# Rescheduling of the precomputed w_down block sums and of the first up-projection load, with a separate pool for one scratch tile

A Trainium2 kernel in Tile, reviewed for correctness before it was run.

## The reference

~~~python
import jax, jax.numpy as jnp
from jax import lax
import numpy as np
D_MODEL = 1024
BATCH = 1
SEQ = 512
DEPTH = 1
N_ATTN_HEADS = 8
HEAD_DIM = 64
ATTN_WIDTH = N_ATTN_HEADS * HEAD_DIM
CONV_GROUPS = 8
CONV_WIDTH = 512
CONV_K = 3
D_FF = 4 * D_MODEL
PLE_DIM = 256
Q_BLOCK = 128
EPS = 1e-6
SPLIT_SIZES = (ATTN_WIDTH, ATTN_WIDTH, ATTN_WIDTH, CONV_WIDTH, CONV_WIDTH, CONV_WIDTH, D_MODEL, D_MODEL)
SPLIT_POINTS = tuple(int(v) for v in np.cumsum(SPLIT_SIZES)[:-1])
D_IN = sum(SPLIT_SIZES)
kernel_name = 'hybrid_stickbreak_shortconv_block'
def rms_norm(x, g):
    xf = x.astype(jnp.float32)
    var = jnp.mean(xf * xf, axis=-1, keepdims=True)
    return (xf * lax.rsqrt(var + EPS) * g.astype(jnp.float32)).astype(x.dtype)
def stick_breaking_attention(q, k, v):
    b, h, s, dh = q.shape
    nblk = s // Q_BLOCK
    scale = dh ** -0.5
    kf = k.astype(jnp.float32)
    vf = v.astype(jnp.float32)
    q_blocks = q.reshape(b, h, nblk, Q_BLOCK, dh).transpose(2, 0, 1, 3, 4)
    key_pos = jnp.arange(s, dtype=jnp.int32)
    starts = jnp.arange(nblk, dtype=jnp.int32) * Q_BLOCK
    def block(args):
        qb, start = args
        z = jnp.einsum('bhqd,bhkd->bhqk', qb.astype(jnp.float32), kf) * scale
        q_pos = start + jnp.arange(Q_BLOCK, dtype=jnp.int32)
        causal = key_pos[None, :] < q_pos[:, None]
        log_beta = jax.nn.log_sigmoid(z)
        log_keep = jnp.where(causal, log_beta - z, 0.0)
        between = lax.cumsum(log_keep, axis=3, reverse=True) - log_keep
        w = jnp.where(causal, jnp.exp(log_beta + between), 0.0)
        return jnp.einsum('bhqk,bhkd->bhqd', w, vf)
    out = lax.map(block, (q_blocks, starts))
    return out.transpose(1, 2, 0, 3, 4).reshape(b, h, s, dh).astype(q.dtype)
def causal_depthwise_conv(u, w):
    c = u.shape[-1]
    return lax.conv_general_dilated(
        u, w[:, None, :].astype(u.dtype), window_strides=(1,),
        padding=((CONV_K - 1, 0),), dimension_numbers=('NWC', 'WIO', 'NWC'),
        feature_group_count=c)
def setup_inputs(seed: int = 0) -> dict:
    key = jax.random.key(seed)
    ks = jax.random.split(key, 20)
    f32 = jnp.float32
    def nrm(k, shape, fan_in):
        return jax.random.normal(k, shape, f32) * (fan_in ** -0.5)
    def gain(k, shape):
        return jnp.ones(shape, f32) + 0.05 * jax.random.normal(k, shape, f32)
    return {
        'x': jax.random.normal(ks[0], (BATCH, SEQ, D_MODEL), f32),
        'p': jax.random.normal(ks[1], (DEPTH, BATCH, SEQ, PLE_DIM), f32),
        'g_pre_mix': gain(ks[2], (DEPTH, D_MODEL)),
        'w_in': nrm(ks[3], (DEPTH, D_MODEL, D_IN), D_MODEL),
        'b_gate': 0.1 * jax.random.normal(ks[4], (DEPTH, 2 * D_MODEL), f32),
        'w_conv': nrm(ks[5], (DEPTH, CONV_K, CONV_WIDTH), CONV_K),
        'w_attn_out': nrm(ks[6], (DEPTH, ATTN_WIDTH, D_MODEL), ATTN_WIDTH),
        'w_conv_out': nrm(ks[7], (DEPTH, CONV_WIDTH, D_MODEL), CONV_WIDTH),
        'w_o': nrm(ks[8], (DEPTH, D_MODEL, D_MODEL), D_MODEL),
        'g_post_mix': gain(ks[9], (DEPTH, D_MODEL)),
        'g_pre_mlp': gain(ks[10], (DEPTH, D_MODEL)),
        'w_up': nrm(ks[11], (DEPTH, D_MODEL, D_FF), D_MODEL),
        'w_down': nrm(ks[12], (DEPTH, D_FF, D_MODEL), D_FF),
        'g_post_mlp': gain(ks[13], (DEPTH, D_MODEL)),
        'g_ple': gain(ks[14], (DEPTH, D_MODEL)),
        'w_ple_gate': nrm(ks[15], (DEPTH, D_MODEL, D_MODEL), D_MODEL),
        'w_ple_proj': nrm(ks[16], (DEPTH, PLE_DIM, D_MODEL), PLE_DIM),
    }
def reference(x, p, g_pre_mix, w_in, b_gate, w_conv, w_attn_out, w_conv_out, w_o,
              g_post_mix, g_pre_mlp, w_up, w_down, g_post_mlp, g_ple, w_ple_gate, w_ple_proj):
    bsz, seq, _ = x.shape
    for i in range(DEPTH):
        h = rms_norm(x, g_pre_mix[i])
        proj = h @ w_in[i]
        q, k, v, cb, cc, cu, ga, gc = jnp.split(proj, SPLIT_POINTS, axis=-1)
        def heads(t):
            return t.reshape(bsz, seq, N_ATTN_HEADS, HEAD_DIM).transpose(0, 2, 1, 3)
        o = stick_breaking_attention(heads(q), heads(k), heads(v))
        o = o.transpose(0, 2, 1, 3).reshape(bsz, seq, ATTN_WIDTH)
        y_attn = o @ w_attn_out[i]
        y_conv = (cb * causal_depthwise_conv(cc * cu, w_conv[i])) @ w_conv_out[i]
        gates = jax.nn.sigmoid(jnp.concatenate([ga, gc], axis=-1) + b_gate[i])
        gate_attn, gate_conv = jnp.split(gates, 2, axis=-1)
        mixed = (gate_attn * y_attn + gate_conv * y_conv) @ w_o[i]
        x = x + rms_norm(mixed, g_post_mix[i])
        h = rms_norm(x, g_pre_mlp[i])
        f = jnp.square(jax.nn.relu(h @ w_up[i])) @ w_down[i]
        x = x + rms_norm(f, g_post_mlp[i])
        ple_gate = jax.nn.sigmoid(rms_norm(x, g_ple[i]) @ w_ple_gate[i])
        x = x + ple_gate * (p[i] @ w_ple_proj[i])
    return x
_drawn_inputs = setup_inputs
def setup_inputs(seed=0):
    import zlib
    import numpy as np
    out = dict(_drawn_inputs(seed))
    spreads = {}
    factors = {'g_ple': 23.681}
    for name, (base, spread) in spreads.items():
        noise = np.random.default_rng([zlib.crc32(name.encode()), seed]).standard_normal(out[name].shape)
        drawn = base * np.exp(spread * noise) if base else spread * noise
        out[name] = __import__('jax').numpy.asarray(drawn.astype(out[name].dtype))
    for name, factor in factors.items():
        out[name] = (out[name] * factor).astype(out[name].dtype)
    return out
~~~

## The kernel before

This version passed the check below.

~~~python
from contextlib import ExitStack
import concourse.bass as bass
import concourse.tile as tile
from concourse import mybir
from concourse.masks import make_identity
from concourse._compat import with_exitstack
F32 = mybir.dt.float32
F32R = mybir.dt.float32r
BF16 = mybir.dt.bfloat16
AF = mybir.ActivationFunctionType
ALU = mybir.AluOpType
PE = mybir.EngineType.PE
SP = mybir.EngineType.SP
P = 128
S = 512
D = 1024
NT = S // P
NK = D // P
H = 8
DH = 64
FF = 4096
NJ = FF // P // 2
LATE = 150
EPS = 1e-6
CUTS = [[slice(0, 512), slice(512, 1024)]] * 3 + [[slice(0, 512), slice(512, 768), slice(768, 1024)]]
BLK = {3: (0, 512), 2: (512, 384), 0: (896, 128), 1: (1024, 256)}
WBLK = {0: (0, 512), 1: (512, 384), 3: (896, 128), 2: (1024, 256)}
@with_exitstack
def hybrid_block(ctx, tc, x, p, g_pre_mix, w_in, b_gate, w_conv, w_attn_out, w_conv_out, w_o,
                 g_post_mix, g_pre_mlp, w_up, w_down, g_post_mlp, g_ple, w_ple_gate, w_ple_proj, out):
    nc = tc.nc
    ctx.enter_context(tc.manual_schedule(engines={PE, SP}))
    x = x[0]
    out = out[0]
    p = p[0]
    w_in, w_conv, w_attn_out, w_conv_out = w_in[0], w_conv[0], w_attn_out[0], w_conv_out[0]
    w_o, w_up, w_down, w_pg, w_pp = w_o[0], w_up[0], w_down[0], w_ple_gate[0], w_ple_proj[0]
    big = ctx.enter_context(tc.tile_pool(name="big", bufs=16))
    wts = ctx.enter_context(tc.tile_pool(name="wts", bufs=13))
    raws = ctx.enter_context(tc.tile_pool(name="raws", bufs=4))
    tmp = ctx.enter_context(tc.tile_pool(name="tmp", bufs=7))
    gbp = ctx.enter_context(tc.tile_pool(name="gbp", bufs=2))
    one = ctx.enter_context(tc.tile_pool(name="one", bufs=1))
    sml = ctx.enter_context(tc.tile_pool(name="sml", bufs=8))
    psp = ctx.enter_context(tc.tile_pool(name="psp", bufs=8, space=bass.MemoryType.PSUM))
    sums = ctx.enter_context(tc.tile_pool(name="sums", bufs=1, space=bass.MemoryType.DRAM))
    def bigt(shape, dt=F32R, name="big"):
        return big.tile(shape, dt, tag="big", name=name)
    def bank():
        return psp.tile([P, 512], F32, tag="ps", name="ps")
    def tm(dt=F32):
        return tmp.tile([P, 512], dt, tag="tmp", name="tmp")
    def split(hi, lo, src):
        nc.scalar.copy(hi, src)
        nc.vector.tensor_tensor(lo, src, hi.bitcast(F32), op=ALU.subtract)
    def weights(loads, shape):
        raw = raws.tile(shape, F32, tag="raw", name="raw")
        for sel, src in loads(raw):
            nc.sync.dma_start(sel, src)
        lo = wts.tile(shape, F32R, tag="w", name="wlo")
        hi = wts.tile(shape, F32R, tag="w", name="whi")
        half = shape[1] // 2
        for sl in (slice(0, half), slice(half, 2 * half)):
            split(hi[:, sl], lo[:, sl], raw[:, sl])
        return hi, lo
    def w4(dt=F32):
        return wts.tile([P, 2, 512], dt, tag="w", name="w4")
    def wcols(w, c0):
        src = w[:, c0:c0 + P].rearrange("(k p) m -> p k m", p=P)
        return weights(lambda t: [(t, src)], [P, NK, P])
    def wrow(w, k):
        return weights(lambda t: [(t, w[k * P:(k + 1) * P, :])], [P, D])
    def mm3(ps, lh, ll, rh, rl, start, stop, onto=False):
        nc.tensor.matmul(ps, lh, rh, start=start, stop=False, skip_group_check=onto)
        nc.tensor.matmul(ps, lh, rl, start=False, stop=False, skip_group_check=onto)
        nc.tensor.matmul(ps, ll, rh, start=False, stop=stop, skip_group_check=onto)
    def proj(w, xs, nk=NK, k0=0):
        ps = bank()
        for k in range(nk):
            xh, xl = xs(k)
            mm3(ps, w[0][:, k0 + k], w[1][:, k0 + k], xh, xl, k == 0, k == nk - 1)
        return ps
    ident = one.tile([P, P], F32, name="ident")
    make_identity(nc, ident)
    mhalf = one.tile([P, 1], F32, name="mhalf")
    nc.gpsimd.memset(mhalf, -0.5)
    junk = one.tile([P, D], BF16, name="junk")
    cols = one.tile([P, 28], F32, name="cols")
    gcol = one.tile([P, NK], F32, name="gcol")
    def gain(g):
        t = gbp.tile([P, D], F32, tag="gb", name="gb")
        nc.sync.dma_start(t, g.broadcast_to([P, D]))
        return t
    def rstd_of(parts):
        ss = []
        for a in parts:
            s = sml.tile([P, 1], F32, tag="ss", name="ss")
            nc.scalar.activation(junk[:, 0:a.shape[-1]], a, AF.Square, scale=1.0 / 32.0, accum_out=s)
            ss.append(s)
        m = sml.tile([P, 1], F32, tag="ms", name="ms")
        if len(ss) == 1:
            nc.vector.tensor_scalar(m, ss[0], EPS, None, op0=ALU.add)
        else:
            nc.vector.scalar_tensor_tensor(m, ss[0], EPS, ss[1], op0=ALU.add, op1=ALU.add)
        r = sml.tile([P, 1], F32, tag="rs", name="rs")
        nc.gpsimd.tensor_tensor(r, m, mhalf, op=ALU.pow)
        return r
    def transposed2(dst, hn, t):
        tok = slice(t * P, (t + 1) * P)
        for g in range(2):
            ps = bank()
            for i in range(4):
                nc.tensor.transpose(ps[:, i * P:(i + 1) * P], hn[g][:, i * P:(i + 1) * P], ident)
            split(dst[0][g][:, :, tok], dst[1][g][:, :, tok], ps.rearrange("p (a b) -> p a b", b=P))
    def hpair(name):
        return ([bigt([P, 4, S], name=name + "h") for _ in range(2)],
                [bigt([P, 4, S], name=name + "l") for _ in range(2)])
    def mov(hp):
        return lambda k: (hp[0][k // 4][:, k % 4, :], hp[1][k // 4][:, k % 4, :])
    xin = [bigt([P, 2, D], F32, "xin") for _ in range(2)]
    vr = [bigt([P, 4, 512], F32, "vr") for _ in range(2)]
    vw = ([bigt([P, 4, 512], name="vh") for _ in range(2)], [bigt([P, 4, 512], name="vl") for _ in range(2)])
    def load_x(t):
        nc.sync.dma_start(xin[t // 2][:, t % 2, :], x[t * P:(t + 1) * P, :])
    def load_v(i):
        nc.sync.dma_start(vr[i // 2][:, 2 * (i % 2):2 * (i % 2) + 2, :],
                          w_in[i * 256:(i + 1) * 256, 1024:1536].rearrange("(k p) m -> p k m", p=P))
    def split_v(i):
        split(vw[0][i // 4][:, i % 4], vw[1][i // 4][:, i % 4], vr[i // 4][:, i % 4])
    load_x(0)
    grow = one.tile([8, P], F32, name="grow")
    nc.sync.dma_start(grow, g_pre_mix.rearrange("o (a b) -> (o a) b", b=P))
    load_x(1)
    for i in range(4):
        load_v(i)
    load_x(2)
    load_x(3)
    crow = one.tile([28, P], F32, name="crow")
    nc.sync.dma_start(crow[0:16, :], b_gate.rearrange("o (a b) -> (o a) b", b=P))
    nc.sync.dma_start(crow[16:28, :], w_conv.rearrange("o (a b) -> (o a) b", b=P))
    nc.scalar.activation(cols[:, 0:1], mhalf, AF.Sigmoid)
    warm = bank()
    def warmup(n):
        for _ in range(n):
            nc.tensor.transpose(warm[:, 0:P], ident, ident)
    h1 = hpair("h1")
    v2 = [bigt([P, 2, H, P], name="v2") for _ in range(2)]
    def head_scale(t, r):
        xt = xin[t // 2][:, t % 2, :]
        for hf in range(2):
            cs = slice(hf * 512, (hf + 1) * 512)
            done = nc.vector.tensor_scalar(xt[:, cs], xt[:, cs], r, None, op0=ALU.mult)
        return done
    def head_turn(t):
        xt = xin[t // 2][:, t % 2, :]
        ps = []
        for g in range(2):
            ps.append(bank())
            for i in range(4):
                k = 4 * g + i
                nc.tensor.transpose(ps[g][:, i * P:(i + 1) * P], xt[:, k * P:(k + 1) * P], ident)
        return ps
    def head_split(t, ps, ks):
        tok = slice(t * P, (t + 1) * P)
        for k in ks:
            g, i = k // 4, k % 4
            hi, lo = h1[0][g][:, i, tok], h1[1][g][:, i, tok]
            pk = ps[g][:, i * P:(i + 1) * P]
            nc.scalar.activation(hi, pk, AF.Copy, scale=gcol[:, k:k + 1])
            nc.vector.scalar_tensor_tensor(lo, pk, gcol[:, k:k + 1], hi.bitcast(F32), op0=ALU.mult, op1=ALU.subtract)
    def v_mm(t, ps, k):
        tok = slice(t * P, (t + 1) * P)
        mm3(ps, h1[0][k // 4][:, k % 4, tok], h1[1][k // 4][:, k % 4, tok],
            vw[0][k // 4][:, k % 4, :], vw[1][k // 4][:, k % 4, :], k == 0, k == NK - 1)
    def v_out(t, ps):
        split(v2[t // 2][:, t % 2, :, 0:DH], v2[t // 2][:, t % 2, :, DH:P], ps.rearrange("p (h d) -> p h d", d=DH))
    warmup(14)
    pc = bank()
    nc.tensor.transpose(pc[:, 0:8], grow, ident[0:8, 0:8])
    warmup(8)
    xs = [xin[t // 2][:, t % 2, :] for t in range(NT)]
    rs = {0: rstd_of([xs[0]])}
    nc.scalar.copy(gcol, pc[:, 0:8])
    scaled = head_scale(0, rs[0])
    with tc.issue_after(scaled.ins):
        rs[1] = rstd_of([xs[1]])
    ps0 = head_turn(0)
    head_split(0, ps0, range(0, 4))
    split_v(0)
    head_scale(1, rs[1])
    vps = [bank(), bank()]
    v_mm(0, vps[0], 0)
    ps1 = head_turn(1)
    split_v(1)
    head_split(1, ps1, range(0, 2))
    head_split(0, ps0, range(4, 6))
    head_split(1, ps1, range(2, 4))
    v_mm(0, vps[0], 1)
    for k in range(2):
        v_mm(1, vps[1], k)
    for k in range(2, NK):
        split_v(k)
        if k == 2:
            head_split(1, ps1, range(4, 6))
        if k == 3:
            for t in range(2):
                head_split(t, [ps0, ps1][t], range(6, 8))
        if k == 4:
            rs[2] = rstd_of([xs[2]])
            head_scale(2, rs[2])
        if k == 6:
            ps2 = head_turn(2)
        if k == 7:
            head_split(2, ps2, range(8))
            rs[3] = rstd_of([xs[3]])
            head_scale(3, rs[3])
        for t in range(2):
            v_mm(t, vps[t], k)
    for t in range(2):
        v_out(t, vps[t])
    for t in range(2, NT):
        ps = bank()
        for k in range(NK):
            if t == 2 and k == 4:
                head_split(3, head_turn(3), range(8))
            v_mm(t, ps, k)
        v_out(t, ps)
    pc = bank()
    nc.tensor.transpose(pc[:, 0:28], crow, ident[0:28, 0:28])
    nc.scalar.copy(cols, pc[:, 0:28])
    hx = mov(h1)
    wd = w_down.rearrange("(h j p) n -> j h p n", h=2, p=P)
    wsum = [sums.tile([P, 4, 2, 512], F32, name=f"wsum{i}") for i in range(NJ // 2)]
    unsaved = []
    def save_sums():
        while unsaved:
            dst, src = unsaved.pop(0)
            nc.sync.dma_start(dst, src)
    made = iter(range(NJ))
    def make_sums(eng=None):
        eng = eng or nc.gpsimd
        save_sums()
        j = next(made)
        q = []
        for h in range(2):
            t = w4()
            nc.sync.dma_start(t, wd[j][h].rearrange("p (c n) -> p c n", c=2))
            q += [t[:, 0], t[:, 1]]
        dst = wsum[j // 2][:, :, j % 2, :]
        o = [w4(), w4()]
        t1, t2, t3, t4 = (o[i // 2][:, i % 2] for i in range(4))
        for r, x_, y_ in ((t1, q[1], q[0]), (t2, q[3], t1), (t3, q[3], q[1]), (t4, q[2], t2)):
            eng.tensor_tensor(r, x_, y_, op=ALU.subtract)
        unsaved.extend([(dst[:, 0:2], o[0]), (dst[:, 2:4], o[1])])
    def proj_q(j):
        a, b = st = [bigt([P, 3, S], name="st") for _ in range(2)]
        ps = proj(wcols(w_in, j * P), hx)
        nc.scalar.copy(a[0:64, 0], ps[0:64])
        nc.vector.tensor_tensor(a[64:128, 0], ps[0:64], a[0:64, 0].bitcast(F32), op=ALU.subtract)
        nc.scalar.copy(b[64:128, 0], ps[64:128])
        nc.vector.tensor_tensor(b[0:64, 0], ps[64:128], b[64:128, 0].bitcast(F32), op=ALU.subtract)
        return st
    def proj_k(j, st):
        ps = proj(wcols(w_in, 512 + j * P), hx)
        for s_, r, o in ((st[0], slice(0, 64), slice(64, 128)), (st[1], slice(64, 128), slice(0, 64))):
            for d in (r, o):
                nc.scalar.copy(s_[d, 1], ps[r])
                nc.vector.tensor_tensor(s_[d, 2], ps[r], s_[r, 1].bitcast(F32), op=ALU.subtract)
    def scores(st):
        beta = bigt([P, 1280], F32, "beta")
        keep = bigt([P, 1280], F32, "keep")
        for group in ((3,), (2, 0), (1,)):
            ps = bank()
            base = BLK[group[0]][0]
            for qb in group:
                c0, n = BLK[qb]
                c0 -= base
                lhs = st[:, 0, qb * P:(qb + 1) * P]
                nc.tensor.matmul(ps[:, c0:c0 + n], lhs, st[:, 1, 0:n], start=True, stop=False)
                nc.tensor.matmul(ps[:, c0:c0 + n], lhs, st[:, 2, 0:n], start=False, stop=True)
            n = sum(BLK[qb][1] for qb in group)
            nc.scalar.activation(beta[:, base:base + n], ps[:, 0:n], AF.Sigmoid, scale=0.125)
            nc.scalar.activation(keep[:, base:base + n], ps[:, 0:n], AF.Sigmoid, scale=-0.125)
        for qb in (3, 2, 0, 1):
            c0, n = BLK[qb]
            dg = slice(c0 + n - P, c0 + n)
            for t_, fill in ((beta, 0.0), (keep, 1.0)):
                nc.gpsimd.affine_select(t_[:, dg], t_[:, dg], pattern=[[-1, P]], compare_op=ALU.is_gt,
                                        fill=fill, base=0, channel_multiplier=1)
            kr = keep[:, c0:c0 + n][:, ::-1]
            nc.vector.tensor_tensor_scan(kr, kr, kr, 1.0, op0=ALU.mult, op1=ALU.bypass)
            nc.vector.tensor_tensor(beta[:, c0:c0 + n - 1], beta[:, c0:c0 + n - 1], keep[:, c0 + 1:c0 + n],
                                    op=ALU.mult)
        return beta
    def wtrans(w):
        wh = bigt([P, 1280], name="wth")
        wl = bigt([P, 1280], name="wtl")
        for group in ((0,), (1, 3), (2,)):
            ps = bank()
            base = WBLK[group[0]][0]
            n = 0
            for kb in group:
                c0 = WBLK[kb][0] - base
                for qb in range(kb, NT):
                    o = BLK[qb][0] + kb * P
                    nc.tensor.transpose(ps[:, c0 + (qb - kb) * P:c0 + (qb - kb + 1) * P], w[:, o:o + P], ident)
                n += WBLK[kb][1]
            split(wh[:, base:base + n], wl[:, base:base + n], ps[:, 0:n])
        return wh, wl
    oy_h = [bigt([P, 4, S], name="oyh") for _ in range(2)]
    oy_l = [bigt([P, 4, S], name="oyl") for _ in range(2)]
    def av(h, wt, of):
        ps = bank()
        for kb in range(NT):
            c0, n = WBLK[kb]
            lhs = v2[kb // 2][:, kb % 2, h, :]
            for i in range(2):
                nc.tensor.matmul(ps[:, kb * P:S], lhs, wt[i][:, c0:c0 + n], start=(kb == 0 and i == 0),
                                 stop=(kb == NT - 1 and i == 1))
        r, o = (slice(0, 64), slice(64, 128)) if h % 2 == 0 else (slice(64, 128), slice(0, 64))
        sh = tm()
        nc.scalar.copy(sh[r], ps[o])
        nc.vector.tensor_tensor(of[r], ps[r], sh[r], op=ALU.add)
        if h % 2 == 1:
            split(oy_h[0][:, h // 2], oy_l[0][:, h // 2], of)
    def conv_c(c):
        ps = proj(wcols(w_in, 2048 + c * P), hx)
        ct = tm()
        nc.scalar.copy(ct, ps)
        return ct
    def conv_u(c, ct):
        ps = proj(wcols(w_in, 2560 + c * P), hx)
        nc.vector.tensor_tensor(ct, ct, ps, op=ALU.mult)
        y = tm()
        wc = [cols[:, 16 + i * 4 + c:17 + i * 4 + c] for i in range(3)]
        nc.vector.tensor_scalar(y, ct, wc[2], None, op0=ALU.mult)
        for i, d in ((1, 1), (0, 2)):
            nc.vector.scalar_tensor_tensor(y[:, d:S], ct[:, 0:S - d], wc[i], y[:, d:S], op0=ALU.mult, op1=ALU.add)
        return y
    def conv_b(c, y):
        ps = proj(wcols(w_in, 1536 + c * P), hx)
        nc.vector.tensor_tensor(y, ps, y, op=ALU.mult)
        split(oy_h[1][:, c], oy_l[1][:, c], y)
    def gate(j, which):
        ps = proj(wcols(w_in, 3072 + 1024 * which + j * P), hx)
        sg = tm()
        nc.scalar.activation(sg, ps, AF.Sigmoid, bias=cols[:, 8 * which + j:8 * which + j + 1])
        return sg
    with tc.high_priority(-LATE):
        make_sums(nc.vector)
    st = proj_q(0)
    with tc.high_priority(-LATE):
        make_sums(nc.vector)
    proj_k(0, st)
    ct = conv_c(0)
    sg = [None, None]
    for j in range(4):
        wa = scores(st[0])
        wb = scores(st[1])
        y = conv_u(j, ct)
        conv_b(j, y)
        ta = wtrans(wa)
        if j < 3:
            st = proj_q(j + 1)
        else:
            sg[0] = gate(0, 0)
        tb = wtrans(wb)
        if j < 3:
            proj_k(j + 1, st)
        else:
            sg[1] = gate(0, 1)
        of = tm()
        with tc.high_priority(-LATE):
            make_sums(nc.vector)
        av(2 * j, ta, of)
        av(2 * j + 1, tb, of)
        if j < 3:
            ct = conv_c(j + 1)
    m_h = [bigt([P, 4, S], name="mh") for _ in range(2)]
    m_l = [bigt([P, 4, S], name="ml") for _ in range(2)]
    xr = [bigt([P, 2, D], F32, "xr") for _ in range(2)]
    pf = bigt([P, NT, 256], F32, "pf")
    pt = bigt([P, 4, S], name="pt")
    wpl = bigt([P, 2, D], name="wpl")
    wph = bigt([P, 2, D], name="wph")
    wpr = bigt([P, 2, D], F32, "wpr")
    def oyc(part):
        return lambda k: (oy_h[part][:, k, :], oy_l[part][:, k, :])
    for j in range(NK):
        if j > 1:
            make_sums()
        sa, sc = sg if j == 0 else (next_gate if j == 1 else gate(j, 0), gate(j, 1))
        def two(t, j=j):
            return [(t[:, 4 * i:4 * i + 4], w[:, j * P:(j + 1) * P].rearrange("(k p) m -> p k m", p=P))
                    for i, w in ((1, w_conv_out), (0, w_attn_out))]
        wo2 = weights(two, [P, NK, P])
        save_sums()
        py = proj(wo2, oyc(1), 4, 4)
        nc.vector.tensor_tensor(sc, sc, py, op=ALU.mult)
        if j == 0:
            next_gate = gate(1, 0)
        py = proj(wo2, oyc(0), 4, 0)
        nc.vector.tensor_tensor(sa, sa, py, op=ALU.mult)
        nc.vector.tensor_tensor(sa, sa, sc, op=ALU.add)
        split(m_h[j // 4][:, j % 4], m_l[j // 4][:, j % 4], sa)
        if j == 3:
            for t in range(NT):
                nc.sync.dma_start(xr[t // 2][:, t % 2, :], x[t * P:(t + 1) * P, :])
        if j == 6:
            nc.sync.dma_start(pf, p[0].rearrange("(t p) d -> p t d", p=P))
            nc.sync.dma_start(wpr, w_pp.rearrange("(k p) m -> p k m", p=P))
            split(wph, wpl, wpr)
        if j == 7:
            for kk in range(2):
                ps = bank()
                for t in range(NT):
                    nc.tensor.transpose(ps[:, t * P:(t + 1) * P], pf[:, t, kk * P:(kk + 1) * P], ident)
                split(pt[:, kk], pt[:, 2 + kk], ps)
    def rows(nk, stat, w, tail, chain):
        acc = {}
        held = {}
        for k in range(nk):
            if nk == NK and k == 0:
                make_sums()
            if nk == NK and k == 3:
                save_sums()
            wk = wrow(w, k)
            if k >= nk - tail:
                held[k] = wk
                continue
            sh, sl = stat(k)
            for t in range(NT):
                tok = slice(t * P, (t + 1) * P)
                for hf in range(2):
                    if k == 0:
                        acc[t, hf] = bank()
                    cs = slice(hf * 512, (hf + 1) * 512)
                    mm3(acc[t, hf], sh[:, tok], sl[:, tok], wk[0][:, cs], wk[1][:, cs], k == 0, False)
        for t in range(NT):
            tok = slice(t * P, (t + 1) * P)
            for hf in range(2):
                cs = slice(hf * 512, (hf + 1) * 512)
                for k in range(nk - tail, nk):
                    sh, sl = stat(k)
                    wk = held[k]
                    mm3(acc[t, hf], sh[:, tok], sl[:, tok], wk[0][:, cs], wk[1][:, cs], False, k == nk - 1)
            chain(t, [acc[t, 0], acc[t, 1]])
    def residual1(xt, c, gpost, gnext):
        r = rstd_of([c])
        nc.vector.scalar_tensor_tensor(c, c, r, gpost, op0=ALU.mult, op1=ALU.mult)
        nc.vector.tensor_tensor(xt, xt, c, op=ALU.add)
        r2 = rstd_of([xt])
        nc.vector.scalar_tensor_tensor(c, xt, r2, gnext, op0=ALU.mult, op1=ALU.mult)
        return [c[:, 0:512], c[:, 512:1024]]
    def residual(xt, accs, gpost, gnext):
        r = rstd_of(accs)
        for hf in range(2):
            cs = slice(hf * 512, (hf + 1) * 512)
            y = tm()
            nc.vector.scalar_tensor_tensor(y, accs[hf], r, gpost[:, cs], op0=ALU.mult, op1=ALU.mult)
            nc.vector.tensor_tensor(xt[:, cs], xt[:, cs], y, op=ALU.add)
        r2 = rstd_of([xt])
        hn = []
        for hf in range(2):
            cs = slice(hf * 512, (hf + 1) * 512)
            y = tm()
            nc.vector.scalar_tensor_tensor(y, xt[:, cs], r2, gnext[:, cs], op0=ALU.mult, op1=ALU.mult)
            hn.append(y)
        return hn
    gpm = gain(g_post_mix)
    gml = gain(g_pre_mlp)
    hn1 = {}
    h2 = hpair("h2")
    hf = [bigt([P, 2, 4, 256], F32, "hf") for _ in range(2)]
    x1s = [sums.tile([P, 2, D], F32, name=f"x1s{i}") for i in range(2)]
    pps = [sums.tile([P, 2, D], F32, name=f"pps{i}") for i in range(2)]
    def turn2(t):
        tok = slice(t * P, (t + 1) * P)
        for g in range(2):
            ps = bank()
            for i in range(4):
                nc.tensor.transpose(ps[:, i * P:(i + 1) * P], hn1[t][g][:, i * P:(i + 1) * P], ident)
            p3 = ps.rearrange("p (a b) -> p a b", b=P)
            split(h2[0][g][:, :, tok], h2[1][g][:, :, tok], p3)
            nc.scalar.copy(hf[t // 2][:, g, :, (t % 2) * P:(t % 2 + 1) * P], p3)
    def chain1(t, accs):
        hn1[t] = residual(xr[t // 2][:, t % 2, :], accs, gpm, gml)
        if t % 2 == 1:
            nc.scalar.dma_start(x1s[t // 2], xr[t // 2])
        if t > 1:
            turn2(t - 2)
    rows(NK, lambda k: (m_h[k // 4][:, k % 4], m_l[k // 4][:, k % 4]), w_o, 4, chain1)
    make_sums()
    pp = [bigt([P, 2, D], F32, "pp") for _ in range(2)]
    for t in range(NT):
        tok = slice(t * P, (t + 1) * P)
        for h_ in range(2):
            cs = slice(h_ * 512, (h_ + 1) * 512)
            ps = bank()
            for kk in range(2):
                mm3(ps, pt[:, kk, tok], pt[:, 2 + kk, tok], wph[:, kk, cs], wpl[:, kk, cs], kk == 0, kk == 1)
            nc.scalar.copy(pp[t // 2][:, t % 2, cs], ps)
            if (t, h_) == (1, 0):
                turn2(2)
        if t % 2 == 1:
            nc.scalar.dma_start(pps[t // 2], pp[t // 2])
    af = [bigt([P, 4, S], F32, "af") for _ in range(8)]
    def relu2(c, ps):
        r = tm()
        nc.scalar.activation(r, ps, AF.Relu)
        nc.vector.scalar_tensor_tensor(af[c // 4][:, c % 4], ps, 0.0, r, op0=ALU.max, op1=ALU.mult)
    hm = mov(h2)
    FIRST = 2
    wu, ups = {}, {}
    for half in range(2):
        ns = slice(half * 256, (half + 1) * 256)
        for c in (0, NJ):
            if half == 0:
                wu[c] = wcols(w_up, c * P)
                ups[c] = bank()
            for k in range(NK):
                xh, xl = hm(k)
                mm3(ups[c][:, ns], wu[c][0][:, k], wu[c][1][:, k], xh[:, ns], xl[:, ns], k == 0, k == NK - 1)
            if half == 0 and c == 0:
                turn2(3)
            if half == 1:
                relu2(c, ups[c])
    f11, f21, f12, f22 = hf[0][:, 0], hf[0][:, 1], hf[1][:, 0], hf[1][:, 1]
    nc.vector.tensor_tensor(f11, f12, f11, op=ALU.subtract)
    nc.vector.tensor_tensor(f12, f22, f12, op=ALU.subtract)
    nc.vector.tensor_tensor(f22, f22, f11, op=ALU.subtract)
    nc.vector.tensor_tensor(f21, f21, f22, op=ALU.subtract)
    rt = {}
    for n, f in ((6, f22), (7, f12), (4, f21)):
        both = bigt([P, 2, 4, 256], name="tb")
        rt[n] = both[:, 0], both[:, 1]
        split(*rt[n], f)
    for n, r, c in ((1, 0, 0), (2, 1, 0), (3, 1, 1), (5, 0, 1)):
        cs = slice(c * 256, (c + 1) * 256)
        rt[n] = h2[0][r][:, :, cs], h2[1][r][:, :, cs]
    def quarter(m, n, g):
        return af[g + 4 * n][:, :, m * 256:(m + 1) * 256]
    up_s, up_ps, ct = {}, {}, {}
    def up_load(c):
        r = []
        for h in range(2):
            raw = raws.tile([P, NK, P], F32, tag="raw", name="raw")
            nc.sync.dma_start(raw, w_up[:, (c + h * NJ) * P:(c + h * NJ + 1) * P].rearrange("(k p) m -> p k m", p=P))
            r.append(raw)
        a11, a12, a21, a22 = r[0][:, 0:4], r[0][:, 4:8], r[1][:, 0:4], r[1][:, 4:8]
        def both(lo_n, hi_n, src):
            lo, hi = (wts.tile([P, NK, P], F32R, tag="w", name="us") for _ in range(2))
            split(hi, lo, src)
            up_s[c, lo_n] = hi[:, 0:4], lo[:, 0:4]
            up_s[c, hi_n] = hi[:, 4:8], lo[:, 4:8]
        both(1, 2, r[0])
        s1 = tm().rearrange("p (k m) -> p k m", m=P)
        nc.vector.tensor_tensor(s1, a21, a22, op=ALU.add)
        nc.vector.tensor_tensor(a21, a11, a21, op=ALU.subtract)
        nc.vector.tensor_tensor(a11, s1, a11, op=ALU.subtract)
        nc.vector.tensor_tensor(a12, a12, a11, op=ALU.subtract)
        both(6, 3, r[0])
        both(7, 4, r[1])
        one_ = wts.tile([P, 2, 4, P], F32R, tag="w", name="us1")
        split(one_[:, 0], one_[:, 1], s1)
        up_s[c, 5] = one_[:, 0], one_[:, 1]
    def up_mm(c, n):
        onto = n in (6, 5, 3, 4)
        key = {6: 1, 5: 1, 3: 1, 4: 7}.get(n, n)
        if not onto:
            up_ps[c, n] = bank()
        ps = up_ps[c, key][:, 0:256]
        sh, sl = up_s[c, n]
        th, tl = rt[n]
        for k in range(4):
            mm3(ps, sh[:, k], sl[:, k], th[:, k], tl[:, k], k == 0 and not onto, k == 3, onto)
        if n == 1:
            ct[c] = [tm(), tm()]
            nc.scalar.copy(ct[c][0][:, 0:256], ps)
        c11, c12, c21, c22 = (ct[c][i // 2][:, 256 * (i % 2):256 * (i % 2) + 256] for i in range(4))
        if n == 2:
            nc.vector.tensor_tensor(c11, ps, c11, op=ALU.add)
        elif n == 6:
            nc.scalar.copy(c21, ps)
        elif n == 7:
            nc.scalar.copy(c22, ps)
        elif n == 5:
            nc.vector.tensor_tensor(c22, ps, c22, op=ALU.add)
        elif n == 4:
            nc.vector.tensor_tensor(c21, ps, c21, op=ALU.add)
        elif n == 3:
            nc.scalar.copy(c12, ps)
            for h in range(2):
                nc.scalar.activation(ct[c][h], ct[c][h], AF.Relu)
                nc.scalar.activation(af[c // 4 + 4 * h][:, c % 4], ct[c][h], AF.Square)
            if c % 4 == 3:
                g = c // 4
                nc.vector.tensor_tensor(quarter(1, 0, g), quarter(1, 0, g), quarter(1, 1, g), op=ALU.add)
    for c in range(1, FIRST):
        for h in range(2):
            relu2(c + h * NJ, proj(wcols(w_up, (c + h * NJ) * P), hm))
    split(*rt[5], f11)
    order = sorted((7 * c + 2 * i, c, n) for c in range(FIRST, NJ) for i, n in enumerate((1, 2, 6, 7, 5, 4, 3)))
    up_load(FIRST)
    for _, c, n in order:
        if n == 6 and c + 1 < NJ:
            up_load(c + 1)
            if c in (4, 8):
                make_sums(nc.vector)
            if c in (6, 10):
                save_sums()
        up_mm(c, n)
    gpl = gain(g_post_mlp)
    gle = gain(g_ple)
    NI = NJ // 2
    ORDER = (1, 2, 6, 7, 5, 3, 4)
    LEFT = {1: (0, 0), 2: (0, 1), 6: (0, 0), 7: (0, 0), 5: (1, 0), 3: (0, 1), 4: (1, 1)}
    RIGHT = {1: (0, 0), 2: (1, 0), 3: (1, 1)}
    MADE = {5: 0, 6: 1, 7: 2, 4: 3}
    tiles, stat = {}, {}
    def load_t(n, i):
        raw = raws.tile([P, 2, 512], F32, tag="raw", name="raw")
        if n in RIGHT:
            r, c = RIGHT[n]
            r0 = r * FF // 2 + i * 2 * P
            src = w_down[r0:r0 + 2 * P, c * 512:(c + 1) * 512].rearrange("(k p) n -> p k n", p=P)
        else:
            src = wsum[i][:, MADE[n]]
        nc.sync.dma_start(raw, src)
        lo, hi = w4(F32R), w4(F32R)
        split(hi, lo, raw)
        for u in range(2):
            tiles[n, 2 * i + u] = hi[:, u], lo[:, u]
    def load_s(n, g):
        if (n, g) == (1, 0):
            hi, lo = (wts.tile([P, 4, 256], F32R, tag="w", name="s0") for _ in range(2))
        else:
            both = bigt([P, 2, 4, 256], name="sb")
            hi, lo = both[:, 0], both[:, 1]
        split(hi, lo, quarter(*LEFT[n], g))
        for v in range(4):
            stat[n, 4 * g + v] = hi[:, v], lo[:, v]
        a11, a12 = quarter(0, 0, g), quarter(0, 1, g)
        if n == 1:
            nc.vector.tensor_tensor(a11, quarter(1, 0, g), a11, op=ALU.subtract)
        elif n == 2:
            nc.vector.tensor_tensor(a12, a12, a11, op=ALU.subtract)
        elif n == 6:
            nc.vector.tensor_tensor(a11, quarter(1, 1, g), a11, op=ALU.subtract)
    back = {}
    xr2 = lambda t: back['x', t // 2][:, t % 2, :]
    def reload(name, src):
        for i in range(2):
            back[name, i] = bigt([P, 2, D], F32, name)
            nc.sync.dma_start(back[name, i], src[i])
    cx = {}
    hn2 = {}
    h3 = []
    acc = {}
    def chain2(t):
        hn2[t] = residual1(xr2(t), cx[t].rearrange("p a b -> p (a b)"), gpl, gle)
    def done(n, t):
        ps = acc[n, t]
        if n == 1:
            cx[t] = w4()
            cx[t + 2] = w4()
            nc.scalar.copy(cx[t][:, 0], ps)
        elif n == 2:
            nc.vector.tensor_tensor(cx[t][:, 0], ps, cx[t][:, 0], op=ALU.add)
        elif n == 6:
            nc.scalar.copy(cx[t + 2][:, 0], ps)
        elif n == 5:
            nc.scalar.copy(cx[t + 2][:, 1], ps)
            nc.scalar.copy(cx[t][:, 1], ps)
            nc.vector.tensor_tensor(cx[t + 2][:, 1], acc[7, t], cx[t + 2][:, 1], op=ALU.add)
        elif n == 3:
            nc.vector.tensor_tensor(cx[t][:, 1], ps, cx[t][:, 1], op=ALU.add)
        elif n == 4:
            nc.vector.tensor_tensor(cx[t + 2][:, 0], ps, cx[t + 2][:, 0], op=ALU.add)
    pgw = {}
    def load_pg(k):
        wl, wh = bigt([P, 2, D], name="pgl"), bigt([P, 2, D], name="pgh")
        for kk in range(2):
            pgw[k + kk] = (wh[:, kk], wl[:, kk])
            raw = raws.tile([P, D], F32, tag="raw", name="raw")
            nc.sync.dma_start(raw, w_pg[(k + kk) * P:(k + kk + 1) * P, :])
            split(wh[:, kk], wl[:, kk], raw)
    def turn(t):
        if not h3:
            h3.extend(hpair("h3"))
        transposed2(h3, hn2[t], t)
    plan_t = [(n, i) for n in ORDER for i in range(NI)]
    plan_s = [(n, g) for n in ORDER for g in range(4)]
    AFTER = {(7, 0): lambda: reload('x', x1s), (4, 6): lambda: reload('p', pps), (3, 7): lambda: chain2(0), (4, 1): lambda: chain2(1), (4, 2): lambda: load_pg(0),
             (4, 4): lambda: load_pg(2), (4, 5): lambda: turn(0)}
    nt = ns = 0
    for n, i in plan_t:
        while ns < min(len(plan_s), plan_s.index((n, i // 2)) + 3):
            load_s(*plan_s[ns])
            ns += 1
        while nt < min(len(plan_t), plan_t.index((n, i)) + 4):
            load_t(*plan_t[nt])
            nt += 1
        for t in range(2):
            if i == 0:
                acc[n, t] = acc[{6: 1, 5: 6, 4: 7}[n], t] if n in (6, 5, 4) else bank()
            ts = slice(t * P, (t + 1) * P)
            for j in (2 * i, 2 * i + 1):
                sh, sl = stat[n, j]
                th, tl = tiles[n, j]
                mm3(acc[n, t], sh[:, ts], sl[:, ts], th, tl, j == 0 and n in (1, 2, 7, 3),
                    j == NJ - 1, n in (6, 5, 4))
            if i == NI - 1:
                done(n, t)
        if (n, i) in AFTER:
            AFTER[n, i]()
    turn(1)
    for t in range(2, NT):
        chain2(t)
        for k in range(2 * t, 2 * t + 2):
            pgw[k] = wrow(w_pg, k)
    def gated(t, cs, ps):
        n = cs.stop - cs.start
        sg = tm()[:, 0:n]
        nc.scalar.activation(sg, ps, AF.Sigmoid)
        nc.vector.tensor_tensor(sg, sg, back['p', t // 2][:, t % 2, cs], op=ALU.mult)
        nc.vector.tensor_tensor(sg, sg, xr2(t)[:, cs], op=ALU.add)
        nc.sync.dma_start(out[t * P:(t + 1) * P, cs], sg)
    def pg_mm(ps, t, cs, k):
        tok = slice(t * P, (t + 1) * P)
        mm3(ps, h3[0][k // 4][:, k % 4, tok], h3[1][k // 4][:, k % 4, tok],
            pgw[k][0][:, cs], pgw[k][1][:, cs], k == 0, k == NK - 1)
    top = [(t, cs, bank()) for t in range(2) for cs in CUTS[0]]
    for half in range(2):
        for t in range(2):
            for k in range(4 * half, 4 * half + 4):
                for t_, cs, ps in top[2 * t:2 * t + 2]:
                    pg_mm(ps, t, cs, k)
            if (half, t) == (1, 1):
                turn(2)
            if (half, t) == (1, 0):
                for args in top[:2]:
                    gated(*args)
    turn(3)
    for args in top[2:]:
        gated(*args)
    for t in range(2, NT):
        for cs in CUTS[t]:
            ps = bank()[:, 0:cs.stop - cs.start]
            for k in range(NK):
                pg_mm(ps, t, cs, k)
            gated(t, cs, ps)
_INS = ['x', 'p', 'g_pre_mix', 'w_in', 'b_gate', 'w_conv', 'w_attn_out', 'w_conv_out', 'w_o', 'g_post_mix',
        'g_pre_mlp', 'w_up', 'w_down', 'g_post_mlp', 'g_ple', 'w_ple_gate', 'w_ple_proj']
_OUTS = [((1, 512, 1024), 'float32')]
def kernel(**inputs):
    import numpy as _np
    import concourse.bacc as _bacc
    import concourse.tile as _tile
    from concourse import mybir as _mybir
    from concourse.bass_utils import run_bass_kernel_spmd as _run
    nc = _bacc.Bacc("TRN2", target_bir_lowering=False, num_devices=1, dynamic_dma_scratch_size=1024)
    arrays, args = {}, []
    for name in _INS:
        a = _np.ascontiguousarray(inputs[name])
        arrays[f"in_{name}_dram"] = a
        args.append(nc.dram_tensor(f"in_{name}_dram", a.shape, _mybir.dt.from_np(a.dtype), kind="ExternalInput").ap())
    for i, (shape, dtype) in enumerate(_OUTS):
        dt = _mybir.dt.from_np(_np.dtype(dtype))
        args.append(nc.dram_tensor(f"out_{i}_dram", shape, dt, kind="ExternalOutput").ap())
    with _tile.TileContext(nc) as tc:
        hybrid_block(tc, *args)
    r = _run(nc, [arrays], core_ids=[0])
    got = tuple(r.results[0][f"out_{i}_dram"] for i in range(len(_OUTS)))
    return got[0]
~~~

## The change

The change moves all sixteen `make_sums` steps, which build the w_down block differences and park them in the `wsum` DRAM tiles, ahead of the up-projection, so that the vector engine no longer does that work inside the up loop. The gate loop takes one more step (`j > 0`) and `rows` takes two (`k in (0, 2)`), each followed by its store at `k in (1, 3)`. The first `up_load` is issued before the last plain up-projections so that its weights are ready earlier. The scratch `s1` gets its own two-slot pool, and `tmp` gives up two slots to pay for it.

~~~diff
--- before.py
+++ after.py
@@ -37,9 +37,10 @@
     w_o, w_up, w_down, w_pg, w_pp = w_o[0], w_up[0], w_down[0], w_ple_gate[0], w_ple_proj[0]
     big = ctx.enter_context(tc.tile_pool(name="big", bufs=16))
     wts = ctx.enter_context(tc.tile_pool(name="wts", bufs=13))
     raws = ctx.enter_context(tc.tile_pool(name="raws", bufs=4))
-    tmp = ctx.enter_context(tc.tile_pool(name="tmp", bufs=7))
+    tmp = ctx.enter_context(tc.tile_pool(name="tmp", bufs=5))
+    s1p = ctx.enter_context(tc.tile_pool(name="s1p", bufs=2))
     gbp = ctx.enter_context(tc.tile_pool(name="gbp", bufs=2))
     one = ctx.enter_context(tc.tile_pool(name="one", bufs=1))
     sml = ctx.enter_context(tc.tile_pool(name="sml", bufs=8))
     psp = ctx.enter_context(tc.tile_pool(name="psp", bufs=8, space=bass.MemoryType.PSUM))
@@ -386,9 +387,9 @@
     wpr = bigt([P, 2, D], F32, "wpr")
     def oyc(part):
         return lambda k: (oy_h[part][:, k, :], oy_l[part][:, k, :])
     for j in range(NK):
-        if j > 1:
+        if j > 0:
             make_sums()
         sa, sc = sg if j == 0 else (next_gate if j == 1 else gate(j, 0), gate(j, 1))
         def two(t, j=j):
             return [(t[:, 4 * i:4 * i + 4], w[:, j * P:(j + 1) * P].rearrange("(k p) m -> p k m", p=P))
@@ -419,11 +420,11 @@
     def rows(nk, stat, w, tail, chain):
         acc = {}
         held = {}
         for k in range(nk):
-            if nk == NK and k == 0:
+            if k in (0, 2):
                 make_sums()
-            if nk == NK and k == 3:
+            if k in (1, 3):
                 save_sums()
             wk = wrow(w, k)
             if k >= nk - tail:
                 held[k] = wk
@@ -553,9 +554,9 @@
             split(hi, lo, src)
             up_s[c, lo_n] = hi[:, 0:4], lo[:, 0:4]
             up_s[c, hi_n] = hi[:, 4:8], lo[:, 4:8]
         both(1, 2, r[0])
-        s1 = tm().rearrange("p (k m) -> p k m", m=P)
+        s1 = s1p.tile([P, 4, P], F32, tag="s1", name="s1")
         nc.vector.tensor_tensor(s1, a21, a22, op=ALU.add)
         nc.vector.tensor_tensor(a21, a11, a21, op=ALU.subtract)
         nc.vector.tensor_tensor(a11, s1, a11, op=ALU.subtract)
         nc.vector.tensor_tensor(a12, a12, a11, op=ALU.subtract)
@@ -595,21 +596,17 @@
                 nc.scalar.activation(af[c // 4 + 4 * h][:, c % 4], ct[c][h], AF.Square)
             if c % 4 == 3:
                 g = c // 4
                 nc.vector.tensor_tensor(quarter(1, 0, g), quarter(1, 0, g), quarter(1, 1, g), op=ALU.add)
+    up_load(FIRST)
     for c in range(1, FIRST):
         for h in range(2):
             relu2(c + h * NJ, proj(wcols(w_up, (c + h * NJ) * P), hm))
     split(*rt[5], f11)
     order = sorted((7 * c + 2 * i, c, n) for c in range(FIRST, NJ) for i, n in enumerate((1, 2, 6, 7, 5, 4, 3)))
-    up_load(FIRST)
     for _, c, n in order:
         if n == 6 and c + 1 < NJ:
             up_load(c + 1)
-            if c in (4, 8):
-                make_sums(nc.vector)
-            if c in (6, 10):
-                save_sums()
         up_mm(c, n)
     gpl = gain(g_post_mlp)
     gle = gain(g_ple)
     NI = NJ // 2
~~~

## The check

The check is the build for the chip, then a run in the instruction-level simulator with its race detector on. The run must end, and the outputs must be finite and agree with the reference within bounds. The ways it can end:

A. it passes
B. a data race: two accesses to the same memory (SBUF, PSUM or DRAM) that nothing orders, a PSUM bank conflict among them
C. a semaphore race: a wait that different increments can meet, or an increment or clear that is not ordered with a wait and can change what the wait sees
D. deadlock or hang: instructions wait on each other for ever, whether the build finds the cycle, the simulator stops, or the run times out
E. NaN or inf turns up in an output or on the way
F. wrong values: finite, but they differ from the reference by more than the check allows
G. a read of memory that was never written or still holds another tile's data, or an access out of bounds
H. the build refuses the kernel: no space, an operand or instruction that the hardware rules do not allow, or a check of the builder such as low-precision accumulation
I. the chip stops the program with an error

## The review, before the run

**Sums: production count.** `made = iter(range(NJ))` allows 16 steps.
- Two steps come before the head loop (indices 0 and 1) and four inside it (2 to 5).
- `if j > 0` gives seven (6 to 12), and `k in (0, 2)` gives two (13 and 14).
- The unchanged `make_sums()` after `rows(...)` gives index 15.

The total is 16, so `next(made)` neither runs out nor falls short.

**Sums: store count.** This is the place that deserves the least trust. `make_sums` does not store its own result. It ends in `unsaved.extend(...)`, and the DMA is issued only by a later `save_sums()`.
- The remaining callers are the start of the next `make_sums`, the gate loop after `wo2`, and `rows` at `k in (1, 3)`.
- Index 13 is stored at k=1 and index 14 at k=3.
- Index 15 is made after `rows` returns. The old code flushed the step in that position through the `make_sums(nc.vector)` at c=4, and flushed its own last step at c=10. The change deletes all of those calls.
- No `save_sums()` follows, so two entries stay in the Python list and their DMAs are never emitted.

The lost destination is `wsum[15 // 2][:, :, 15 % 2, :]`, that is `wsum[7][:, :, 1, :]`, for all four sums. It is read: `load_t(n, 7)` for n in 6, 7, 5, 4 takes `src = wsum[i][:, MADE[n]]`, which has shape [P, 2, 512] and includes index 1. No dependency can order a read after a write that does not exist.

The first such read is the `load_t(6, 7)` DMA. It brings never-written DRAM into `raw`. The simulator fills such memory with NaN, so by the code `split` and the matmuls for j=15 would carry NaN into `acc`, then `cx`, then the output, if nothing stops the run before that. The cause is an uninitialised read, and the symptom may be reported as NaN. Zero-filled DRAM would instead give wrong values.

**tmp with 5 slots.** The tight spot is `chain1(2)`.
- `hn1[0]` and `hn1[1]` hold 4 slots. The `y` tiles pass through the fifth, and then `hn[0]` of t=2 takes it.
- `hn[1]` must wait for `hn1[0]`, whose last readers are the `turn2(0)` transposes, later in the code.
- Those transposes need only `hn1[0]` and the banks freed from `acc[0, *]`. PE reaches them without `hn[1]`, and DVE is not manually scheduled. The wait resolves, and t=3 repeats the pattern.
- In the up loop, column c spans positions 7c to 7c+12 and c+2 starts at 7c+14. At most two `ct` pairs are live, which is 4 slots.
- The head loop's end needs `sg` twice, `of` and `sh`, which is 4.

**s1p.** Two 2 KiB slots replace two 2 KiB `tmp` slots, so SBUF use is unchanged. `s1` keeps its shape [P, 4, P].

**Early `up_load(FIRST)`.** It takes 7 of the 13 `wts` slots. The `wu` tiles (4) are freed by earlier PE work, and each following `wcols` takes 2. Two columns make 11, so it fits. `raws` rotates through 4 slots freed by splits. The `rt[5]` split still follows the matmuls that read the old `h2`.

**Steady `up_load`.** Two tiles from c-1, five from c and seven new ones make 14 against 13. The last, `one_`, waits for `up_mm(c-1, 3)`, which does not need it. The passing version had the same wait.

**SP order in `rows`.** The store at k=1 waits on gpsimd work fed by loads already issued on SP, so there is no cycle. The source tiles of the lost store are released after their gpsimd writes.

**PSUM.** Bank allocation and the start/stop flags are untouched.

Chances: A 3%, B 1%, C 1%, D 4%, E 36%, F 5%, G 48%, H 2%, I 0%.

Forecast: G

## The result

The version produced NaN or inf.

~~~text
NonfiniteError: wsum7_420 has 65536 nan elements, 50%
~~~

## The repair

A later version passed the same check. Against the failing version:

~~~diff
--- before.py
+++ after.py
@@ -598,6 +598,7 @@
                 g = c // 4
                 nc.vector.tensor_tensor(quarter(1, 0, g), quarter(1, 0, g), quarter(1, 1, g), op=ALU.add)
     up_load(FIRST)
+    save_sums()
     for c in range(1, FIRST):
         for h in range(2):
             relu2(c + h * NJ, proj(wcols(w_up, (c + h * NJ) * P), hm))
~~~

## Why

**The fault.** `make_sums` does not store what it computes. It ends in `unsaved.extend([(dst[:, 0:2], o[0]), (dst[:, 2:4], o[1])])`. The DMA is issued only when a later `save_sums()` runs, either on its own or as the opening call of the next `make_sums`.

**The count after the change.**
- Indices 0 to 5 come from the two calls before the head loop and the four inside it.
- Indices 6 to 12 come from the gate loop under `if j > 0:`.
- Indices 13 and 14 come from `rows` under `if k in (0, 2):`. They are flushed under `if k in (1, 3):`.
- Index 15 comes from the `make_sums()` after the `rows` call.

That is 16 steps, so `made` is used up exactly. Index 15 leaves two entries in `unsaved`, and no `save_sums()` follows. The old code still had flushes after that place: the `make_sums(nc.vector)` at c of 4 or 8 opens with one, and `if c in (6, 10):` calls one. The change deleted all of these, so the last two DMAs are never emitted.

**The message.** The lost destination is `wsum[7][:, :, 1, :]`. `load_t(n, 7)` for n in 6, 7, 5 and 4 reads `src = wsum[i][:, MADE[n]]`, of shape [128, 2, 512], which is 131072 elements. Index 0 was stored with step 14. Index 1 was not, and it is 128 × 512 = 65536 elements, exactly half. The tool says `wsum7_420 has 65536 nan elements, 50%`. The whole tile has 524288 elements, half of which would be 262144. The figure therefore fits one such read and not the whole tile. The NaN is the simulator's fill of memory that was never written.

**The repair.** It adds one line, `save_sums()`, after `up_load(FIRST)`. At that place the list holds exactly the two entries of step 15. The call emits both stores ahead of every `load_t` in code order, so the write exists and can be ordered before the reads. This cures the fault: the missing data now reaches `wsum7`. It does not merely hide the NaN.

**What is not part of the fault.** The repair leaves `tmp` at 5 slots, the new `s1p` pool, the early `up_load(FIRST)`, `if j > 0:` and the new `k` tests as they were, and that version passes. Those lines were not at fault in themselves. The new tests make two more steps early, so with the later calls deleted the `make_sums()` after `rows` makes the last step.

**What is not settled.** The message does not say which of the four reads was reported. SP is under `manual_schedule` and n=6 comes before the other three in `ORDER`, so `load_t(6, 7)` is the likely one. Placing the flush directly after the last `make_sums()` should also work by the code, but it was not run.

## On a chip

Yes, it would do harm: by the code, the store is never emitted, so the loads would fetch whatever the DRAM tile happened to hold, and block 15 of four of the seven products would use it. Nothing shown says what that memory holds on a chip, so wrong finite values are as possible as NaN.

## The review in hindsight

The review found the cause. It counted 16 productions against the remaining flushes, saw that "two entries stay in the Python list and their DMAs are never emitted", and named `wsum[7][:, :, 1, :]`, index 1, as the part that is read unwritten.

It then chose G, giving E 36% against 48%. Its sentence "The cause is an uninitialised read, and the symptom may be reported as NaN" was true in both halves. What went wrong is the weight between them: the failure was classed by cause, while this run was classed by what the tool reported, which was NaN. The review had itself said that never-written memory is filled with NaN. Here such memory, in the DRAM tile `wsum7`, is read as a float32 value. That points to E.

The path it traced for the NaN, through `split` and the matmuls to the output, follows the code, but the report did not need it: the message names `wsum7_420` itself, with a count that fits the read's own shape.

## What to carry to other kernels

When work is queued in a Python list and emitted by a later call, count the flushes as well as the producers, and check that a flush follows the last producer and comes before the first read of its data. A change that moves or deletes the later producers can delete the flush that an earlier one relied on. Where the simulator fills unwritten memory with NaN, a lost store can appear as a non-finite value at the first load, and the share of NaN in that load shows how much of it was never written; the code must say which slice that is.
